# A change to a kernel

A Trainium2 kernel in raw Bass. Each change is traced through the code before it is run; then its result is given, and at the end why.

## The inputs

From the reference program:

~~~python
D_MODEL = 1024
BATCH = 1
SEQ = 512
DEPTH = 1
DA_HEADS = 8
DA_DH = 64
DA_QK = DA_HEADS * 2 * DA_DH
DA_V = DA_HEADS * 2 * DA_DH
DA_QBLOCK = 128
ROPE_THETA = 10000.0
GDN_HEADS = 8
GDN_DK = 128
GDN_DV = 128
GDN_QK = GDN_HEADS * GDN_DK
GDN_VW = GDN_HEADS * GDN_DV
GDN_CONV_DIM = 2 * GDN_QK + GDN_VW
CONV_K = 5
GDN_CHUNK = 64
N_EXPERTS = 16
EXPERT_FF = 2048
CAP_FACTOR = 2
NORM_EPS = 1e-6
IN_WIDTH = 2 * DA_QK + DA_V + GDN_CONV_DIM + GDN_VW + 4 * GDN_HEADS + 2 * D_MODEL
CHUNK = 64
BAND_PREV = 8
BAND = (BAND_PREV + 1) * CHUNK
REL_CLIP = 256
N_REL = REL_CLIP + CHUNK
W_A = D_MODEL // 2
HEAD_A = 64
H_A = W_A // HEAD_A
W_B = D_MODEL // 2
HEAD_B = 64
H_B = W_B // HEAD_B
DECAY_LORA = 64
A_LORA = 64
GATE_LORA = 128
D_FF = 4 * D_MODEL
ATT_COLS = 3 * W_A
RWKV_COLS = 3 * W_B + DECAY_LORA + A_LORA + GATE_LORA
GATE_COLS = 2 * D_MODEL
IN_COLS = ATT_COLS + RWKV_COLS + GATE_COLS
RMS_EPS = 1e-6
GN_EPS = HEAD_B * 1e-5
NEG_INF = -1e30
def setup_inputs(seed=0):
    out = dict(first_inputs(seed))
    for name, value in second_inputs(seed + 1).items():
        if name != "x":
            out[name + "_2"] = value
    return out
def setup_inputs(seed=0):
    import zlib
    import numpy as np
    out = dict(_drawn_inputs(seed))
    spreads = {}
    factors = {'gdn_norm_w': 3.597,
     'lambda_q1': 3.628,
     'lambda_k1': 8.0,
     'subln_w': 2.994,
     'norm2_w': 2.814,
     'lambda_k2': 2.856}
    for name, (base, spread) in spreads.items():
        noise = np.random.default_rng([zlib.crc32(name.encode()), seed]).standard_normal(out[name].shape)
        drawn = base * np.exp(spread * noise) if base else spread * noise
        out[name] = __import__('jax').numpy.asarray(drawn.astype(out[name].dtype))
    for name, factor in factors.items():
        out[name] = (out[name] * factor).astype(out[name].dtype)
    return out
~~~

## The kernel

This version passes the check below. Parts that the changes do not touch are left out, as marked.

~~~python
import math
from contextlib import ExitStack
import numpy as np
import concourse.bass as bass
from concourse import mybir
F32 = mybir.dt.float32
F32R = mybir.dt.float32r
ALU = mybir.AluOpType
ACT = mybir.ActivationFunctionType
AX = mybir.AxisListType
P = 128
T = 512
TC = T // P
D = 1024
DC = D // P
EPS = 1e-6
AH = 8
# ... lines 18 to 42 left out
for _name, _w in (("ident", P), ("ones", P), ("upto", P), ("from", P), ("cos", T), ("sin", T),
# ... lines 44 to 48 left out
def shape_constants():
# ... lines 50 to 54 left out
    put("ident", np.eye(P))
# ... lines 56 to 94 left out
CHAINS = (
# ... lines 96 to 113 left out
    "qk_proj 16, iv_c32_0 16, ro_logits 1, iv_c32_3 8, up_proj 32",
    "qk_rot 16, ab_turned 1, ro_turned 2, dn_proj 23",
    "v_proj 16, iv_c16_0 2, mo_gathered 18, eg2_proj 6",
    "ab_proj 2, b_qk 8, iv_c32_2 8, up_hi 32",
    "ab_cum 1, iv_rows0 16, mo_hturned 32, b_v 8, iv_c16_2 1, up_lo 32",
# ... lines 119 to 124 stand in the diff
    "gn_turned 16, iv_mm2 12",
    "gd_gram 16, r_proj 14",
    "ot_high 2, r_low 8",
    "sc_y0 8, s_rhs 4",
    "sc_y1 8, s_sa 4",
# ... lines 130 to 143 left out
    "qk_raw 16, ab_rows 1, ro_exp 1, m2_tanh 16",
# ... lines 145 to 149 left out
    "at_exp 64, iv_c32_1 16, mo_tanh 32, eg2_done 6, pn1_ln 2",
    "at_pt 32, iv_c16_1 2, mo_y 32, pn1_r 1",
    "an_sq 8, iv_rows1 16, mo_selt 16, pn1_sq 4",
# ... lines 153 to 180 left out
    "ab_t 2, iv_zero1 4, r_halves 7",
    "ab_abs 1, iv_pt1 8, r_prev 14",
    "ab_sp 2, iv_sel 2, r_shift 14",
    "ab_g 1, gd_neg 4, r_sig 9",
    "ab_gcc 2, gd_qdec 8, t_cum 4",
# ... lines 186 to 192 stand in the diff
    "at_pd 32, ro_slot 1, iv_rows3 8",
    "at_o 8, ro_pos 2, iv_low3 5",
    "ot_low 2, t_cs 8",
    "an_scaled 8, t_bonus 4",
    "pads 1, t_max 4",
    "gc_tap 96, mo_start 4",
    "gc_silu 24, mo_pair 15",
    "gn_ss 16, mo_sel 56",
    "gn_q 2, t_norm 4",
# ... lines 202 to 238 left out
M_X = (M_SMALL + 1846) // 8 * 8
# ... lines 240 to 244 left out
M_DYN = M_HI + 2 * SLOT
# ... lines 246 to 248 left out
def build_program(nc, a):
    ctx = ExitStack()
    with ctx:
        sbuf_at = (nc.sbuf_base + 127) // 128 * 128
        S = nc.alloc_sbuf_tensor_at("S", [P, M_END], F32, offset=sbuf_at)
        PS = ctx.enter_context(nc.psum_tensor("PS", [P, 8, 512], F32))
        sems = {}
        def sem(name):
            first = CHAIN_OF.get(name, (name, 0))[0]
            if first not in sems:
                sems[first] = ctx.enter_context(nc.semaphore(first))
            return sems[first]
        def count(name, value):
            return sem(name), value + CHAIN_OF.get(name, (name, 0))[1]
        def at(off, *shape):
            n = 1
            for s in shape:
                n *= s
            v = S[:, off:off + n]
            if len(shape) == 2:
                v = v.rearrange("p (a b) -> p a b", a=shape[0])
            elif len(shape) == 3:
                v = v.rearrange("p (a b c) -> p a b c", a=shape[0], b=shape[1])
            return v
# ... lines 273 to 290 left out
        def spread(col, n):
            return col.unsqueeze(2).to_broadcast([P, col.shape[1], n])
        def every(m, k):
            return m.unsqueeze(1).to_broadcast([P, k, m.shape[1]])
        def grid(v, k):
            return v.rearrange("p (a b) -> p a b", a=k)
        ident, ones = const("ident"), const("ones")
        X = at(M_X, TC, D)
# ... lines 299 to 322 left out
        GC = small(2, TC, 8)
# ... lines 324 to 330 left out
        GCT = diag[:, 0, :]
# ... lines 332 to 407 left out
        def norm_act(act, tag, ready, weight, first=None):
            act.activation(warm, eps, ACT.Ln).then_inc(sem(tag + "_ln"), 1)
            for tc in range(TC):
# ... lines 411 to 415 left out
                act.activation(HT[:, 2 * tc:2 * tc + 2, :], grid(X[:, tc, :], 2), ACT.Square,
                               accum_out=ss[:, tc:tc + 1]).then_inc(sem(tag + "_sq"), 1)
            act.wait_ge(*count(tag + "_sq", TC))
            act.activation(lnv, ss, ACT.Ln, bias=eps, scale=1.0 / D).then_inc(sem(tag + "_ln"), 1)
            act.wait_ge(*count(tag + "_ln", 2))
            act.activation(rs, lnv, ACT.Exp, scale=-0.5).then_inc(sem(tag + "_r"), 1)
# ... lines 422 to 425 left out
        def first_features_act(act):
# ... lines 427 to 431 left out
            for tc in range(TC):
                act.wait_ge(*count(f"x_in{tc}", 16))
                act.activation(SQ1[:, tc, :], X[:, tc, :], ACT.Square, accum_out=ss[:, tc:tc + 1]).then_inc(sem("n1_sq"), 1)
            act.wait_ge(*count("n1_sq", TC))
            act.activation(lnv, ss, ACT.Ln, bias=eps, scale=1.0 / D).then_inc(sem("n1_ln"), 1)
            act.wait_ge(*count("n1_ln", 2))
            act.activation(rs, lnv, ACT.Exp, scale=-0.5).then_inc(sem("n1_r"), 1)
        def first_features_pe(pe):
            pe.wait_ge(*count("ident_in", 16))
            for tc in range(TC):
                pe.wait_ge(*count(f"x_in{tc}", 16))
                for dc in range(DC):
                    mm = pe.transpose(PS[:, dc, block_of(tc)], X[:, tc, dc * P:(dc + 1) * P], ident)
# ... lines 445 to 462 left out
        def norm_dve(dve, tag):
            dve.wait_ge(*count(tag + "_r", 1))
            for tc in range(TC):
                dve.tensor_scalar(diag[:, tc, :], ident, rs[:, tc:tc + 1], None, ALU.mult)\
# ... lines 467 to 472 left out
        def paired(tc, dc):
            o = 256 * (dc // 2) + dc % 2
            return X[:, tc, o:256 * (dc // 2 + 1):2]
        def norm_pe(pe, tag):
            pe.wait_ge(*count(tag + "_dg", TC))
            for dc in range(DC):
                for tc in range(TC):
                    mm = pe.matmul(PS[:, norm_bank(tag, dc), tc * P:(tc + 1) * P], X[:, tc, dc * P:(dc + 1) * P],
                                   diag[:, tc, :], start=True, stop=True)
                mm.then_inc(sem(tag + "_tp"), 1)
        def keep_busy(pe, bank, n, width=256):
            for _ in range(n):
                pe.matmul(PS[:, bank, 0:width], ident, const("mask4")[:, 0:width], start=True, stop=True)
        def keep_warm(pe, bank, n):
            for _ in range(n):
                pe.matmul(PS[:, bank, 256:512], ident, const("mask4")[:, 0:256], start=True, stop=True)
# ... lines 489 to 531 left out
        OA = at(M_DYN + 12288, TC, D)
        A0 = M_DYN + 20480
        qk_raw = [at(A0 + o, T) for o in (0, 512, 2048, 2560)]
        qk_turned = at(A0 + 3072, 2, T)
        qk_tmp = at(A0 + 1024, 2, T)
# ... lines 537 to 543 stand in the diff
        coef = at(A0 + 6288, 32)
# ... lines 545 to 551 stand in the diff
        OT = QT
        QK = [QT[:, h, :] for h in range(8)] + [KT[:, h, :] for h in range(8)]
        A_STEPS = AH * TC
        A_SCALE = 64 ** -0.5
        def attention_pe(pe):
# ... lines 557 to 588 left out
            pe.wait_ge(*count("v_done", 8))
            pe.wait_ge(*count("ab_g", 1))
            pe.wait_ge(*count("ab_copied", 1))
            pe.matmul(PS[:, 4, 0:64], const("upto"), Gd.rearrange("p a b -> p (a b)"), start=True, stop=True)
            pe.matmul(PS[:, 4, 64:128], const("from"), Gd.rearrange("p a b -> p (a b)"), start=True, stop=True)
# ... lines 594 to 605 stand in the diff
                                   start=True, stop=True)
# ... lines 607 to 627 stand in the diff
                if s < A_STEPS:
# ... lines 629 to 635 stand in the diff
                if s >= 3:
                    values(s - 3)
            pe.wait_ge(*count("at_exp", 2 * A_STEPS))
        def heads_out_pe(pe):
            for h in range(AH):
# ... lines 641 to 643 left out
                for tc in range(TC):
                    mm = pe.transpose(PS[:, 4 + h % 2, tc * P:(tc + 1) * P], OA[:, tc, h * P:(h + 1) * P], ident)
                mm.then_inc(sem("an_turned"), 1)
        def attention_pool(pool):
            for kind, n in (("qk", 8), ("v", 4)):
# ... lines 649 to 654 stand in the diff
            act.wait_ge(*count("lam_sum", 1))
            act.activation(lam_e, lam_e, ACT.Exp).then_inc(sem("lam_exp"), 1)
            act.wait_ge(*count("ab_abs", 1))
            act.activation(nexp_a, row("a_log"), ACT.Exp).then_inc(sem("ab_exp"), 1)
            act.activation(tmp16b, tmp16, ACT.Exp, scale=-1.0).then_inc(sem("ab_exp"), 1)
            act.wait_ge(*count("ab_exp", 2))
            act.activation(tmp16b, tmp16b, ACT.Ln, bias=1.0).then_inc(sem("ab_ln"), 1)
            act.activation(BETA, ab[:, :, 16:32], ACT.Tanh, scale=0.5).then_inc(sem("ab_ln"), 1)
        def attention_act(act):
            for p in range(16):
                if p % 2 == 0 and p:
                    split_act(act, after(("qk", p // 2)) or ("v", 0))
# ... lines 667 to 678 stand in the diff
            for j in range(4):
                half, kh = divmod(j, 2)
                split_act(act, after(("v", j)) if j < 3 else ("g", 0, 0))
                if j == 2:
                    act.wait_ge(*count("ab_proj", 1))
# ... lines 684 to 692 left out
            act.activation(NEG_EG, GC, ACT.Exp).then_inc(sem("ab_decays"), 1)
            act.activation(GL, GLAST, ACT.Exp).then_inc(sem("ab_decays"), 1)
            act.wait_ge(*count("ab_kd", 2))
            act.activation(KD, KD, ACT.Exp).then_inc(sem("ab_decays"), 1)
            def exps(i):
                act.wait_ge(*count("at_negmax", i + 1))
# ... lines 699 to 732 stand in the diff
            split_act(act, ("g", 0, 1))
            act.wait_ge(*count("prepared", 4))
            for h in range(AH):
                act.wait_ge(*count("an_turned", h + 1))
# ... lines 737 to 740 left out
        def lambda_dve(dve):
# ... lines 742 to 750 left out
            dve.tensor_reduce(lam_e, lam_p, AX.X, ALU.add).then_inc(sem("lam_sum"), 1)
        def attention_dve(dve):
# ... lines 753 to 758 left out
            for p in range(16):
                dve.wait_ge(*count("qk_raw", p + 1))
                dve.tensor_tensor(QK[p], qk_raw[p % 4], const("cos"), ALU.mult).then_inc(sem("qk_cos"), 1)
# ... lines 762 to 788 left out
            dve.tensor_copy(GC[:, 0, :, :], cum[:, 0, :, 0:8]).then_inc(sem("ab_gcc"), 1)
            dve.tensor_copy(GC[:, 1, :, :], cum[:, 1, :, 8:16]).then_inc(sem("ab_gcc"), 1)
# ... lines 791 to 793 left out
            for d in range(2):
                dve.tensor_tensor(KD[:, d, :, :], GLAST[:, :, 8 * d:8 * d + 8], GC[:, d, :, :], ALU.subtract)\
                    .then_inc(sem("ab_kd"), 1)
            dve.wait_ge(*count("ab_decays", 1))
            dve.tensor_scalar(NEG_EG, NEG_EG, -1.0, None, ALU.mult).then_inc(sem("ab_done"), 1)
# ... lines 799 to 810 stand in the diff
                dve.wait_ge(*count("at_rcp", i + 1))
                dve.scalar_tensor_tensor(coef[:, i:i + 1], sums[:, i, 0:1], nlam, rcp[:, i, 1:2],
                                         ALU.mult, ALU.mult).then_inc(sem("at_coef"), 1)
                dve.wait_ge(*count("at_coef", i + 1))
                if i >= 2:
                    dve.wait_ge(*count("at_turned", i - 1))
                dve.scalar_tensor_tensor(pd[:, i % 2, :], pr[:, i % 2, 1, :], coef[:, i:i + 1], pr[:, i % 2, 0, :],
# ... lines 818 to 834 stand in the diff
                dve.tensor_tensor(o, o, spread(ors[:, :, h], P), ALU.mult).then_inc(sem("an_scaled"), 1)
        RAW = at(M_DYN, 12, T)
        TOK = at(M_DYN + 6144, 12, T)
        XTD = [at(M_DYN + 12288 + 2048 * d, HG, T) for d in range(2)]
# ... lines 839 to 854 left out
        def block_of(c):
            return slice(c * P, (c + 1) * P)
# ... lines 857 to 873 left out
        def write_select(pool, t):
            return pool.tensor_copy(select_rows(t).rearrange("p r (b j) -> p r b j", b=8),
                                    ident.rearrange("p (b r) -> p r b", r=HALF).unsqueeze(3)
                                    .to_broadcast([P, HALF, 8, HALF]))
# ... lines 878 to 1024 left out
        def inv_step_dve(dve, w, n, i):
# ... lines 1026 to 1033 left out
            dve.tensor_tensor(tmp, rows[:, :, s], w["W"][:, :, r:r + 1].to_broadcast([P, 16, m]), ALU.mult)\
# ... lines 1035 to 1037 left out
        def inv_wide_dve(dve, w, n):
            l = w["l"]
            dve.wait_ge(*count(f"iv_step{l}", 31 * (n + 1)))
            for i in range(2):
                dve.tensor_tensor(w["XT32"][:, :, HALF * i:HALF * i + HALF], w["W"],
                                  const("par")[:, i:i + 1].unsqueeze(2).to_broadcast([P, 16, HALF]), ALU.mult)\
# ... lines 1044 to 1078 left out
        def inv_lt_pool(pool, w, n):
            mask = const("lev_f" if w["forward"] else "lev_b")
            pool.tensor_tensor(units(w["LT"]), units(w["PT"]), mask.unsqueeze(1).unsqueeze(1).to_broadcast([P, HG, TC, P]), ALU.mult)\
# ... lines 1082 to 1088 left out
        def group_pe(pe, gr):
            def to_tokens(gi):
# ... lines 1091 to 1093 left out
                for c in range(TC):
                    mm = pe.transpose(PS[:, 2 + gi % 2, block_of(c)], RAW[:, gi % 12, block_of(c)], ident)
# ... lines 1096 to 1117 left out
        def turn_back_pe(pe, gr, places):
            for i in places:
                pe.wait_ge(*count("gn_scaled", 8 * gr + i + 1))
                if i == 0:
                    pe.wait_ge(*count("an_ot", AH))
# ... lines 1123 to 1125 left out
                for c in range(TC):
                    mm = pe.transpose(PS[:, 4 + i % 2, block_of(c)], TOK[:, BACK[i], block_of(c)], ident)
# ... lines 1128 to 1133 left out
        def group_act(act, gr):
# ... lines 1135 to 1142 left out
            for j in range(12):
# ... lines 1144 to 1158 left out
                if j == 11:
                    act.wait_ge(*count("gn_ss", 8 * (gr + 1)))
                    act.activation(rnorm_l, rnorm, ACT.Ln, bias=eps).then_inc(sem("gn_ln"), 1)
                    act.wait_ge(*count("gn_ln", gr + 1))
                    act.activation(rnorm, rnorm_l, ACT.Exp, scale=-0.5).then_inc(sem("gn_r"), 1)
# ... lines 1164 to 1166 left out
                for d, hl in {6: ((0, 0),), 7: ((0, 1), (0, 2)), 8: ((0, 3),), 9: ((1, 0), (1, 1)), 10: ((1, 2), (1, 3))}.get(j, ()):
                    act.wait_ge(*count("gd_neg", 2 * gr + d + 1))
                    for c in range(TC):
                        e = DE[d][:, hl, block_of(c)]
                        mm = act.activation(e, e, ACT.Exp, bias=NGC[:, d, c, HG * gr + hl:HG * gr + hl + 1])
# ... lines 1172 to 1180 left out
        def group_dve(dve, gr):
            def sum_squares(j):
                n = 8 * gr + j
                dve.wait_ge(*count("gn_sq", n + 1))
                dve.tensor_reduce(rnorm[:, j, :], grid(SQ[:, j % 2, :], TC), AX.X, ALU.add).then_inc(sem("gn_ss"), 1)
# ... lines 1186 to 1190 left out
            for j in range(12):
                gi = 12 * gr + j
                tile = 8 * (j // 4) + HG * gr + j % 4
                if j == 11:
                    sum_squares(7)
# ... lines 1196 to 1206 left out
                if 4 <= j < 11:
                    sum_squares(j - 4)
# ... lines 1209 to 1224 left out
        def beta_of(d, h):
            return BETA[:, :, 8 * d + h:8 * d + h + 1].to_broadcast([P, TC, P])
# ... lines 1227 to 1248 left out
        def heads_pe(pe, gr):
# ... lines 1250 to 1255 left out
            for i in range(2):
                pe.wait_ge(*count("gc_silu", 12 * gr + 11 + i))
                for c in range(TC):
                    mm = pe.transpose(PS[:, 6 + i, block_of(c)], RAW[:, 10 + i, block_of(c)], ident)
# ... lines 1260 to 1286 left out
        def heads_act(act, gr):
# ... lines 1288 to 1296 left out
            for d in range(2):
                act.wait_ge(*count(f"gd_erows{d}", 16 * (gr + 1)))
                act.activation(decayed(d), decayed(d), ACT.Exp).then_inc(sem("gd_eg"), 1)
# ... lines 1300 to 1451 left out
                        dve.tensor_copy(q["S"], PS[:, 4 * d + 3, :]).then_inc(sem(f"sc_state{d}"), 1)
                        continue
                    dve.tensor_tensor(grid(q["S"], HG), grid(q["S"], HG), beta_col(GL, d, c, gr), ALU.mult)\
                        .then_inc(sem(f"sc_faded{d}"), 1)
                    dve.wait_ge(*count(f"sc_faded{d}", 2 * gr + s))
                    dve.tensor_tensor(q["S"], q["S"], PS[:, 4 * d + 3, :], ALU.add).then_inc(sem(f"sc_state{d}"), 1)
# ... lines 1458 to 1473 left out
        def head_norms_act(act, gr):
# ... lines 1475 to 1477 left out
            for hl in range(HG):
                act.activation(ZN[gr][:, hl, :], OG[:, HG * gr + hl, :], ACT.Square).then_inc(sem("zn_sq"), 1)
            split_act(act, ("z", 1) if gr else ("g", 1, 1))
            for hl in range(HG):
                act.wait_ge(*count("zn_sum", HG * gr + hl + 1))
                act.activation(ZN[gr][:, hl, :], PS[:, 2 + hl, :], ACT.Ln, bias=eps, scale=1.0 / P).then_inc(sem("zn_ln"), 1)
            for hl in range(HG):
                act.wait_ge(*count("zn_ln", (HG + 1) * gr + 1 + hl + 1))
                act.activation(ZN[gr][:, hl, :], ZN[gr][:, hl, :], ACT.Exp, scale=-0.5).then_inc(sem("zn_r"), 1)
# ... lines 1487 to 1540 left out
        OTL = at(M_DYN, AH, T)
        OTH = [at(M_DYN + (14336 if h < 4 else 10240) + T * h, T) for h in range(AH)]
# ... lines 1543 to 1573 left out
        def merge_pe(pe):
# ... lines 1575 to 1595 left out
            def turn(half, tc):
# ... lines 1597 to 1604 left out
                for dc in range(4):
                    mm = pe.transpose(PS[:, n % 2, block_of(dc)], paired(tc, 4 * half + dc), ident)
# ... lines 1607 to 1636 left out
        def merge_act(act):
# ... lines 1638 to 1658 left out
            for tc in range(TC):
# ... lines 1660 to 1662 left out
                act.activation(SQ2, X[:, tc, :], ACT.Square, accum_out=ss[:, tc:tc + 1]).then_inc(sem("n2_sq"), 1)
            act.wait_ge(*count("n2_sq", TC))
            act.activation(lnv, ss, ACT.Ln, bias=eps, scale=1.0 / D).then_inc(sem("n2_ln"), 1)
            act.wait_ge(*count("n2_ln", 2))
            act.activation(rs, lnv, ACT.Exp, scale=-0.5).then_inc(sem("n2_r"), 1)
        def merge_dve(dve):
# ... lines 1669 to 1699 left out
            for half in range(2):
                for tc in range(TC):
                    dve.wait_ge(*count("out_proj", 8 * half + 4 + tc + 1))
                    xs = X[:, tc, 512 * half:512 * half + 512]
# ... lines 1704 to 1851 left out
        def moe_loads(eng):
# ... lines 1853 to 1861 left out
            eng.dma_start(NORMF, a["rows"][0].unsqueeze(0).to_broadcast([P, D])).then_inc(sem("router_in"), 16)
# ... lines 1863 to 1871 left out
        def router_pe(pe):
            pe.wait_ge(*count("ro_aff", 1))
            for tc in range(TC):
                mm = pe.transpose(PS[0:NE, 3, tc * P:(tc + 1) * P], AFF[:, tc, :], ident)
# ... lines 1876 to 1878 left out
            for tc in range(TC):
                mm = pe.transpose(PS[:, 3, tc * NE:(tc + 1) * NE], CUM[0:NE, tc * P:(tc + 1) * P], ident[0:NE, 0:NE])
            mm.then_inc(sem("ro_turned"), 1)
        def router_act(act):
            act.wait_ge(*count("ro_shift", 1))
            act.activation(AFF, LOG, ACT.Exp).then_inc(sem("ro_exp"), 1)
        def router_dve(dve):
# ... lines 1886 to 1889 left out
            dve.tensor_reduce(rmax, LOG, AX.X, ALU.max).then_inc(sem("ro_max"), 1)
# ... lines 1891 to 1893 left out
            dve.tensor_reduce(rsum, AFF, AX.X, ALU.add).then_inc(sem("ro_sum"), 1)
# ... lines 1895 to 1897 left out
            dve.tensor_tensor(AFF, AFF, spread(rrec, NE), ALU.mult).then_inc(sem("ro_aff"), 1)
# ... lines 1899 to 1915 left out
            dve.tensor_copy(POS.rearrange("p e t -> p t e"), grid(PS[:, 3, 0:TC * NE], TC)).then_inc(sem("ro_pos"), 1)
            dve.wait_ge(*count("ro_pos", 1))
# ... lines 1918 to 1930 left out
        def experts_pe(pe):
# ... lines 1932 to 1962 left out
            def turn_down(i, e):
                for g in range(2):
# ... lines 1965 to 1967 left out
                    for t in range(4):
                        mm = pe.transpose(PS[:, n % 2, t * P:(t + 1) * P], HTOK2[n % 2][:, t:T:4], ident)
# ... lines 1970 to 1992 left out
            def last_scatter():
# ... lines 1994 to 2004 left out
                for dc in (6, 7):
                    for tc in range(TC):
                        mm = pe.transpose(PS[:, dc, block_of(tc)], X[:, tc, block_of(dc)], ident)
                    mm.then_inc(sem("n3_tp"), 1)
            def first_turns(tc):
                pe.wait_ge(*count("mo_acc", 8 * (PAIRS - 1) + 2 * (tc + 1)))
                for dc in range(6):
                    mm = pe.transpose(PS[:, dc, block_of(tc)], X[:, tc, block_of(dc)], ident)
                    if tc == TC - 1:
                        mm.then_inc(sem("n3_tp"), 1)
            def body(i):
# ... lines 2016 to 2022 left out
                for b, sel in enumerate((SELW, SELW2)):
                    for tc in range(TC):
                        mm = pe.transpose(PS[:, b, tc * P:(tc + 1) * P], sel[:, tc, :], ident)
# ... lines 2026 to 2039 left out
            pe.wait_ge(*count("ro_pos", 1))
# ... lines 2041 to 2080 left out
        def experts_dve(dve):
# ... lines 2082 to 2104 left out
            def body(i):
# ... lines 2106 to 2117 left out
                for e in range(2):
# ... lines 2119 to 2133 left out
                    if e == 0 and is_first(i):
                        dve.wait_ge(*count("mo_used", FIRST))
                        for tc in range(TC):
                            dve.tensor_copy(ACCX[:, tc, :], X[:, tc, :]).then_inc(sem("mo_start"), 1)
                        dve.wait_ge(*count("mo_start", TC))
            select(0, None, None)
            dve.tensor_scalar(AFH.rearrange("p e t -> p t e"), AFF, 0.5, None, ALU.mult).then_inc(sem("ro_pos"), 1)
            dve.wait_ge(*count("ro_pos", 2))
# ... lines 2142 to 2144 left out
            for m in range(8):
                dve.wait_ge(*count("mo_scattered", 8 * (PAIRS - 1) + m + 1))
                s = slice(512 * (m % 2), 512 * (m % 2) + 512)
                dve.tensor_tensor(X[:, m // 2, s], ACCX[:, m // 2, s], PS[:, 6 + m % 2, :], ALU.add).then_inc(sem("mo_acc"), 1)
        SQF = at(E0 + 4096, D)
        XW = [at(o, D) for o in (E0 + 5120, E0 + 7168, M_DYN, M_DYN + 1024)]
        def weighted_rows_pool(pool, tc):
# ... lines 2152 to 2156 left out
            pool.tensor_tensor(XW[tc], X[:, tc, :], NORMF, ALU.mult).then_inc(sem("n3_w"), 1)
        def final1_act(act):
            def squares(tc):
                act.wait_ge(*count("mo_acc", 8 * (PAIRS - 1) + 2 * (tc + 1)))
                if tc:
                    act.wait_ge(*count("f1_sq", tc))
                act.activation(SQF, X[:, tc, :], ACT.Square, accum_out=ss[:, tc:tc + 1]).then_inc(sem("f1_sq"), 1)
            def weighted_squares(tc):
                act.wait_ge(*count("n3_w", tc + 1))
                act.activation(XW[tc], XW[tc], ACT.Square, accum_out=ss3[:, tc:tc + 1]).then_inc(sem("n3_sq"), 1)
            act.activation(warm, eps, ACT.Ln).then_inc(sem("f1_ln"), 1)
            squares(0)
            split2_act(act, ("qk", 0))
            squares(1)
# ... lines 2171 to 2175 left out
            for tc in (2, 3):
                squares(tc)
                weighted_squares(tc)
            act.wait_ge(*count("f1_sq", TC))
            act.activation(lnv, ss, ACT.Ln, bias=eps, scale=1.0 / D).then_inc(sem("f1_ln"), 1)
            act.wait_ge(*count("n3_v", 1))
            act.activation(lnv3, lnv3, ACT.Ln, bias=eps2, scale=1.0 / D).then_inc(sem("n3_ln"), 1)
            act.wait_ge(*count("n3_ln", 1))
            act.activation(rs, lnv3, ACT.Exp, scale=-0.5).then_inc(sem("n3_r"), 1)
            act.wait_ge(*count("f1_ln", 2))
            act.activation(rs1, lnv, ACT.Exp, scale=-0.5).then_inc(sem("f1_r"), 1)
# ... lines 2187 to 2193 left out
        def block1_rows_dve(dve):
            dve.wait_ge(*count("f1_r", 1))
            for tc in range(TC):
                dve.scalar_tensor_tensor(X[:, tc, :], X[:, tc, :], rs1[:, tc:tc + 1], NORMF, ALU.mult, ALU.mult)\
# ... lines 2198 to 2216 left out
        full, part, rows2 = (DC, 256), (4, 256), (2, D)
# ... lines 2218 to 2222 left out
        MERGE2_SRC = ((a["proj_a_2"], 0, part), (a["proj_b_2"], 0, part),
# ... lines 2224 to 2299 left out
        def bias_dve(dve):
# ... lines 2301 to 2303 left out
            dve.tensor_copy(e[:, 0:255], r[:, 0:1].to_broadcast([H2, 255])).then_inc(sem("ext_set"), 1)
            dve.tensor_copy(e[:, 575:TOE], r[:, N_REL - 1:N_REL].to_broadcast([H2, TOE - 575])).then_inc(sem("ext_set"), 1)
# ... lines 2306 to 2330 left out
        def band_pe(pe):
# ... lines 2332 to 2355 left out
            def turn(u):
# ... lines 2357 to 2360 left out
                for d in range(2):
                    for kc in range(tc + 1):
                        mm = pe.transpose(PS[:, 4 + d, block_of(kc)], SB[:, u % 4, d, block_of(kc)], ident)
                mm.then_inc(sem("b_turned"), 1)
            def values(u):
# ... lines 2366 to 2369 left out
                for d in range(2):
                    h = 2 * m + d
                    for kc in range(tc + 1):
                        mm = pe.matmul(PS[64 * d:64 * d + 64, 6, block_of(tc)], V2[:, kc, 64 * h:64 * h + 64],
                                       PT2[:, u % 2, d, block_of(kc)], start=(kc == 0), stop=(kc == tc))
# ... lines 2375 to 2404 left out
        def band_act(act):
# ... lines 2406 to 2414 left out
            def exps(u):
                act.wait_ge(*count("b_negmax", u + 1))
                for d in range(2):
                    w = SB[:, u % 4, d, 0:P * (BAND[u][1] + 1)]
                    act.activation(w, w, ACT.Exp, bias=nm2[:, 2 * u + d:2 * u + d + 1],
                                   accum_out=sm2[:, 2 * u + d:2 * u + d + 1]).then_inc(sem("b_exp"), 1)
# ... lines 2421 to 2426 left out
            def output(m):
                act.wait_ge(*count("b_pv", TC * (m + 1)))
                act.activation(YAT[:, m, :], PS[:, 6, :], ACT.Copy).then_inc(sem("b_yat"), 1)
            act.wait_ge(*count("x2_kept", 16))
            for s in range(UNITS2 + 4):
                if s >= 8 and s % TC == 0:
                    output(s // TC - 2)
# ... lines 2434 to 2445 left out
            output(3)
        def band_dve(dve):
# ... lines 2448 to 2457 left out
            for u, (m, tc) in enumerate(BAND):
# ... lines 2459 to 2463 left out
                dve.scalar_tensor_tensor(SB[:, u % 4, :, 0:n], PS[:, b:b + 2, 0:n], A_SCALE, TB[:, 2 * m:2 * m + 2, o:o + n],
                                         ALU.mult, ALU.add).then_inc(sem("b_biased"), 1)
                dve.wait_ge(*count("b_biased", u + 1))
                dve.tensor_reduce(nm2[:, 2 * u:2 * u + 2], SB[:, u % 4, :, 0:n], AX.X, ALU.max, negate=True)\
# ... lines 2468 to 2499 left out
        def turn_pe(pe, n, src):
            if n >= 2:
                pe.wait_ge(*count("t_tok", n - 1 if n < 4 else n))
            for tc in range(TC):
                mm = pe.transpose(PS[:, turned_bank(n), block_of(tc)], src[:, block_of(tc)], ident)
# ... lines 2505 to 2556 left out
        def shift_act(act):
            def gates(m):
                for w, (dst, bias) in enumerate(((LW, s_w0h), (AG, s_a0h))):
                    act.wait_ge(*count("r_low", 2 * m + w + 1))
                    act.activation(dst[:, m, :], PS[:, 4 + 2 * w + m % 2, :], ACT.Tanh, bias=bias[:, m:m + 1], scale=0.5)\
                        .then_inc(sem("r_gates"), 1)
            def key_squares(m):
# ... lines 2564 to 2567 left out
                act.activation(KSQ[m], FR[:, 4 + m, :], ACT.Square, scale=vec("k_k", m)).then_inc(sem("t_sq"), 1)
            def exps(m):
                act.wait_ge(*count("t_cs", 2 * (m + 1)))
                act.activation(KH[:, m, :], CS[m], ACT.Exp, scale=-1.0).then_inc(sem("t_exps"), 1)
                act.activation(LW[:, m, :], LW[:, m, :], ACT.Exp).then_inc(sem("t_exps"), 1)
            for i in range(14):
# ... lines 2574 to 2595 left out
                if i == 8:
# ... lines 2597 to 2599 left out
                    for m in range(4):
                        act.wait_ge(*count("t_ln", m + 1))
                        act.activation(PS[:, 4 + m, :], PS[:, 4 + m, :], ACT.Exp, scale=-0.5, bias=s_c30).then_inc(sem("t_rn"), 1)
                    for m in range(4):
                        act.activation(AR[m][:, :, 1, :], grid(CS[m], TC), ACT.Exp).then_inc(sem("t_exps"), 1)
                if i == 9:
                    act.wait_ge(*count("t_ends", 12))
                    act.activation(e_mid, cmid, ACT.Exp).then_inc(sem("t_ends_exp"), 1)
                    act.activation(e_end, cend, ACT.Exp).then_inc(sem("t_ends_exp"), 1)
                    act.activation(e_rest, e_rest, ACT.Exp).then_inc(sem("t_ends_exp"), 1)
# ... lines 2610 to 2855 left out
        def state_pe(pe):
            heads = [(h, h // 2, h % 2) for h in range(H2)]
            def values(c, bank, part, first, last):
                for h, m, d in heads:
                    mm = pe.matmul(PS[:, bank + d, 64 * m:64 * m + 64], SCO[:, part, h, block_of(c)],
                                   VT[:, c, 64 * h:64 * h + 64], start=(first and h < 2), stop=(last and h >= 6))
                return mm
            def states(c, bank, part, first):
                for h, m, d in heads:
                    s = slice(64 * d, 64 * d + 64)
                    mm = pe.matmul(PS[:, bank + d, 64 * m:64 * m + 64], AR[m][s, c, part, :],
# ... lines 2867 to 2917 left out
        def state_dve(dve):
            def col(t, c):
                return spread(t[:, :, c], 64)
            def bonus_values(half):
# ... lines 2922 to 2924 left out
                dve.tensor_tensor(o, v, bon[:, :, h].unsqueeze(3).to_broadcast([P, TC, 4, 64]), ALU.mult)\
# ... lines 2926 to 2931 left out
            def spreads(c):
# ... lines 2933 to 2935 left out
                dve.tensor_reduce(gm[:, g], y, AX.X, ALU.add).then_inc(sem("g_step"), 1)
# ... lines 2937 to 2941 left out
                dve.tensor_reduce(gv[:, g], SQS, AX.X, ALU.add).then_inc(sem("g_var"), 1)
# ... lines 2943 to 2988 left out
        def rout_act(act):
            act.activation(warm, eps, ACT.Ln).then_inc(sem("g_ln"), 1)
            act.wait_ge(*count("g_var", TC))
            act.activation(gl_, gv, ACT.Ln, bias=s_gneps, scale=1.0 / 64).then_inc(sem("g_ln"), 1)
            act.wait_ge(*count("g_ln", 2))
            act.activation(gv, gl_, ACT.Exp, scale=-0.5).then_inc(sem("g_ln"), 1)
# ... lines 2995 to 3073 left out
        def merge2_act(act):
# ... lines 3075 to 3077 left out
            for k in range(4):
                for m in (2, 3):
                    for name in ahead.get((k, m), ()):
                        split2_act(act, name)
                    for j in range(2):
                        g, gate = 8 * (m - 2) + 2 * k + j, MG_T[:, 2 * (m - 2) + j, :]
                        act.wait_ge(*count("m2_scaled", 4 * k + 2 * (m - 2) + j + 1))
                        act.activation(gate, gate, ACT.Tanh, scale=0.5, bias=s_gbh[:, g:g + 1]).then_inc(sem("m2_tanh"), 1)
# ... lines 3086 to 3136 left out
        def post_square_act(act, tag, U, tc):
            if tc:
                act.wait_ge(*count(tag + "_sq", tc))
            act.activation(SQJ, rows_of(U, tc), ACT.Square, accum_out=ss[:, tc:tc + 1]).then_inc(sem(tag + "_sq"), 1)
        def post_norm_act(act, tag):
            act.wait_ge(*count(tag + "_sq", TC))
            act.activation(lnv, ss, ACT.Ln, bias=eps, scale=1.0 / D).then_inc(sem(tag + "_ln"), 1)
            act.wait_ge(*count(tag + "_ln", 2))
            act.activation(rs, lnv, ACT.Exp, scale=-0.5).then_inc(sem(tag + "_r"), 1)
# ... lines 3146 to 3213 left out
        def ffn_act(act):
# ... lines 3215 to 3221 left out
            act.activation(lnv, ss, ACT.Ln, bias=eps, scale=1.0 / D).then_inc(sem("n4_ln"), 1)
            act.wait_ge(*count("n4_ln", 2))
            act.activation(rs, lnv, ACT.Exp, scale=-0.5).then_inc(sem("n4_r"), 1)
# ... lines 3225 to 3237 left out
            for tc in range(TC):
# ... lines 3239 to 3244 left out
                act.activation(lnv[:, c], ss[:, c], ACT.Ln, bias=eps, scale=1.0 / D).then_inc(sem("pn2_ln"), 1)
                act.wait_ge(*count("pn2_ln", 2 * tc - 2))
                act.activation(rs[:, c], lnv[:, c], ACT.Exp, scale=-0.5).then_inc(sem("pn2_r"), 1)
# ... lines 3248 to 3327 left out
        def block2_sp(sp):
            sp.wait_ge(*count("mo_used", 24 * PAIRS))
            for n, (src, shape, done, value) in enumerate(loads2):
# ... lines 3331 to 3365 left out
                if n == where2[("o", 3)]:
                    sp.wait_ge(*count("m2_proj", 26))
                    sp.dma_start(S[:, M_X:M_X + TC * D], x2_dram).then_inc(sem("x2_back"), 16)
                    sp.dma_start(ROWM, a["rows"][1].unsqueeze(0).to_broadcast([P, D])).then_inc(sem("x2_back"), 16)
                if n == where2[("d", 0)]:
                    sp.wait_ge(*count("pn1_x", TC))
                    sp.dma_start(ROWF, a["rows"][2].unsqueeze(0).to_broadcast([P, D])).then_inc(sem("rowf_in"), 16)
# ... lines 3373 to 3376 left out
            for tc in range(TC):
                sp.wait_ge(*count("pn2_x", tc + 1))
                sp.dma_start(out_v[:, tc, :], X[:, tc, :]).then_inc(sem("stored"), 16)
# ... lines 3380 to 3382 left out
        def _(sp):
            first = list(where)
            sp.dma_start(slot_of(first[0]), loads[0][0]).then_inc(sem("w_loaded0"), 16)
            sp.dma_start(ident, a["shape_constants"][:, 0:P]).then_inc(sem("ident_in"), 16)
            x_v = a["x"][0].rearrange("(tc p) d -> p tc d", p=P)
            for tc in range(TC):
                sp.dma_start(X[:, tc, :], x_v[:, tc, :]).then_inc(sem(f"x_in{tc}"), 16)
# ... lines 3390 to 3393 left out
            sp.dma_start(row("lam"), lv.unsqueeze(0).to_broadcast([P, 256])).then_inc(sem("small_in"), 16)
            sp.dma_start(S[:, M_ROWS:M_ROWS + 32], a["dt_a"].unsqueeze(0).to_broadcast([P, 32])).then_inc(sem("small_in"), 16)
# ... lines 3396 to 3398 left out
            for n, (src, done, value) in enumerate(loads):
# ... lines 3400 to 3404 left out
                if n == where[("g", 0, 2)]:
                    sp.wait_ge(*count("ext_set", 3))
                    sp.dma_start(toe_dram.rearrange("h (p x) -> h p x", p=P)[:, :, 0:TOE],
                                 EXT[0:H2, :].unsqueeze(1).to_broadcast([H2, P, TOE])).then_inc(sem("ext_out"), 16)
                    sp.wait_ge(*count("ab_rows", 1))
                    for d in range(2):
                        rows = gct_dram[32 * d:32 * d + 32, :].rearrange("(h c) t -> c h t", c=TC)
                        sp.dma_start(rows, GCT[32 * d:32 * d + 32, :]).then_inc(sem("gct_out"), 16)
# ... lines 3413 to 3440 left out
                if n == where[("o", 1)]:
                    sp.wait_ge(*count("mg_proj", 32))
                    sp.dma_start(X, a["x"][0].rearrange("(tc p) d -> p tc d", p=P)).then_inc(sem("x_back"), 16)
# ... lines 3444 to 3519 left out
~~~

## The check

Each version is built for the chip and then run in the instruction-level simulator with its race detector on. The run must end, and the outputs must be finite and agree with the reference within bounds. A version can fail by a data race, a semaphore race, a deadlock, NaN or inf, wrong values, a read of memory that it has not written, or a refusal by the build. The simulator fills memory that was never written with NaN and refuses most reads of bytes that still belong to an earlier tile. The race detector takes semaphore waits and drains, with what follows from them, as order. Queue order serves between TensorE's matmuls and transposes, except in the row-tile case below; on another engine it does not order a compute instruction's write after an earlier compute instruction's read, whatever the distance. It also counts as data races, when nothing orders them, two engines on one PSUM bank and 32-partition quadrant, reads included; two matmuls from different row tiles of one tiling mode into one bank and quadrant; and two Pool instructions in which different Q7 cores both read or both write the same 16 partitions, the cores being counted from each operand's start partition. A wait on an engine's compute instruction covers its earlier compute instructions. Most reads of SBUF or PSUM bytes last written under another tensor's name are refused, padding included.

## Change 1, to the kernel above

~~~diff
--- before.py
+++ after.py
@@ -119,6 +119,7 @@
     "at_scores 32, iv_step0 62, mo_used 192, iv_step3 31",
     "at_turned 32, iv_wide0 8, mo_turned 8",
     "at_pv 32, iv_mm0 24, mo_scattered 64, iv_mm3 12",
+    "an_ss 8",
     "an_turned 8, iv_low0 10, b_scores 16, iv_rows2 8",
     "gp_proj 24, b_turned 16, iv_step2 31",
     "gt_turned 24, b_pv 16, iv_wide2 4",
@@ -186,7 +187,7 @@
     "ab_gc 1, gd_rows0 32, t_kk 4",
     "ab_kd 2, gd_erows0 32, t_kp 8",
     "ab_done 2, t_ends 12",
-    "at_max 32, gd_rows1 32, ro_aff 1",
+    "gd_rows1 32, ro_aff 1",
     "at_negmax 32, gd_erows1 32, ro_round 9",
     "at_rcp 32, ro_top 8, iv_asm3 10",
     "at_coef 32, ro_mask 3, iv_diag3 6",
@@ -537,7 +538,6 @@
         pr = at(A0 + 2048, 2, 2, T)
         pd = at(A0 + 4096, 2, T)
         pT = at(A0 + 5120, 2, T)
-        mx = at(A0 + 6144, 4, 2)
         nmx = at(A0 + 6152, 4, 2)
         sums = at(A0 + 6160, 32, 2)
         rcp = at(A0 + 6224, 32, 2)
@@ -545,7 +545,7 @@
         oss = at(A0 + 6320, TC, 8)
         oln = at(A0 + 6352, TC, 8)
         ors = at(A0 + 6384, TC, 8)
-        osq = at(A0 + 6416, TC, P)
+        osq = [at(o, TC, P) for o in (A0 + 6416, A0)]
         WAB2 = at(A0 + 5120, DC, 64)
         WABH, WABL = WAB2[:, :, 0:32], WAB2[:, :, 32:64]
         ABR = at(A0 + 5632, T)
@@ -594,12 +594,12 @@
             pe.matmul(PS[:, 4, 128:192], ones, Gd.rearrange("p a b -> p (a b)"), start=True, stop=True)\
                 .then_inc(sem("ab_cum"), 1)
             def scores(i):
-                h, qc, b = i // TC, i % TC, 2 * (i % 2)
+                h, qc, b = i // TC, i % TC, 2 * (i % 3)
                 if i == 0:
                     pe.wait_ge(*count("qk_done", 16))
                     pe.wait_ge(*count("qk_sin", 16))
-                if i >= 2:
-                    pe.wait_ge(*count("at_exp", 2 * (i - 1)))
+                if i >= 3:
+                    pe.wait_ge(*count("at_exp", 2 * (i - 2)))
                 for t in range(2):
                     s = slice(64 * t, 64 * t + 64)
                     mm = pe.matmul(PS[:, b + t, :], QT[s, h, qc * P:(qc + 1) * P], KT[s, h, :],
@@ -607,21 +607,20 @@
                 mm.then_inc(sem("at_scores"), 1)
             def turn(i):
                 pe.wait_ge(*count("at_pd", i + 1))
-                if i < 2:
-                    pe.wait_ge(*count("ab_done", 2))
-                    pe.wait_ge(*count("ab_rows", 1))
-                else:
-                    pe.wait_ge(*count("at_pt", i - 1))
+                if i:
+                    pe.wait_ge(*count("at_pt", i))
                 for kc in range(TC):
-                    mm = pe.transpose(PS[:, 4 + i % 2, kc * P:(kc + 1) * P], pd[:, i % 2, kc * P:(kc + 1) * P], ident)
+                    mm = pe.transpose(PS[:, 6, kc * P:(kc + 1) * P], pd[:, i % 2, kc * P:(kc + 1) * P], ident)
                 mm.then_inc(sem("at_turned"), 1)
             def values(i):
                 h, qc = i // TC, i % TC
                 pe.wait_ge(*count("at_pt", i + 1))
-                if qc == 0 and h >= 2:
-                    pe.wait_ge(*count("at_o", h - 1))
+                if i == 0:
+                    pe.wait_ge(*count("ab_rows", 1))
+                if qc == 0 and h:
+                    pe.wait_ge(*count("at_o", h))
                 for kc in range(TC):
-                    mm = pe.matmul(PS[:, 6 + h % 2, qc * P:(qc + 1) * P], pT[:, i % 2, kc * P:(kc + 1) * P],
+                    mm = pe.matmul(PS[:, 7, qc * P:(qc + 1) * P], pT[:, i % 2, kc * P:(kc + 1) * P],
                                    V[:, kc, h * P:(h + 1) * P], start=(kc == 0), stop=(kc == TC - 1))
                 mm.then_inc(sem("at_pv"), 1)
             for s in range(A_STEPS + 3):
@@ -629,7 +628,7 @@
                     scores(s)
                 if s == 1:
                     pe.wait_ge(*count("ab_gc", 1))
-                    pe.transpose(PS[0:64, 4, 192:320], GC.rearrange("p d c h -> p (d c h)"), ident)\
+                    pe.transpose(PS[0:64, 7, 0:P], GC.rearrange("p d c h -> p (d c h)"), ident)\
                         .then_inc(sem("ab_turned"), 1)
                 if 2 <= s <= A_STEPS + 1:
                     turn(s - 2)
@@ -649,6 +648,12 @@
                 for j in range(n):
                     split_pool(pool, (kind, j))
             split_pool(pool, ("g", 0, 0))
+            for h in range(AH):
+                pool.wait_ge(*count("at_o", h + 1))
+                if h >= 2:
+                    pool.wait_ge(*count("an_ss", h - 1))
+                o = OA[:, :, h * P:(h + 1) * P]
+                pool.tensor_tensor(osq[h % 2], o, o, ALU.mult).then_inc(sem("an_sq"), 1)
             pool.wait_ge(*count("an_scaled", AH))
             split_pool(pool, ("g", 0, 1))
         def rates_act(act):
@@ -667,12 +672,13 @@
                 act.wait_ge(*count("qk_proj", p + 1))
                 if p >= 4:
                     act.wait_ge(*count("qk_cos", p - 3))
-                act.activation(qk_raw[p % 4], PS[:, p % 4, :], ACT.Copy).then_inc(sem("qk_raw"), 1)
+                part = A_SCALE if p < 8 else 1.0
+                act.activation(qk_raw[p % 4], PS[:, p % 4, :], ACT.Copy, scale=part).then_inc(sem("qk_raw"), 1)
                 if p >= 2:
                     act.wait_ge(*count("qk_sin", p - 1))
                 for k in range(4):
                     mm = act.activation(qk_turned[quadrant(k), p % 2, :], PS[quadrant(k ^ 1), p % 4, :], ACT.Copy,
-                                        scale=1.0 if k % 2 else -1.0)
+                                        scale=part if k % 2 else -part)
                 mm.then_inc(sem("qk_rot"), 1)
             act.wait_ge(*count("wab_in", 16))
             act.activation(r32(WABH), wab, ACT.Copy).then_inc(sem("wab_high"), 1)
@@ -699,34 +705,24 @@
                 if i >= 2:
                     act.wait_ge(*count("at_pd", i - 1))
                 for t in range(2):
-                    act.activation(pr[:, i % 2, t, :], PS[:, 2 * (i % 2) + t, :], ACT.Exp,
-                                   bias=nmx[:, i % 4, t:t + 1], scale=A_SCALE,
+                    act.activation(pr[:, i % 2, t, :], PS[:, 2 * (i % 3) + t, :], ACT.Exp,
+                                   bias=nmx[:, i % 4, t:t + 1],
                                    accum_out=sums[:, i, t:t + 1]).then_inc(sem("at_exp"), 1)
             def copy_turned(i):
                 act.wait_ge(*count("at_turned", i + 1))
                 if i >= 2:
                     act.wait_ge(*count("at_pv", i - 1))
-                act.activation(pT[:, i % 2, :], PS[:, 4 + i % 2, :], ACT.Copy).then_inc(sem("at_pt"), 1)
-            def squares(h):
-                act.wait_ge(*count("at_o", h + 1))
-                if h:
-                    act.wait_ge(*count("an_sq", h))
-                for tc in range(TC):
-                    mm = act.activation(osq[:, tc, :], OA[:, tc, h * P:(h + 1) * P], ACT.Square, accum_out=oss[:, tc, h:h + 1])
-                mm.then_inc(sem("an_sq"), 1)
+                act.activation(pT[:, i % 2, :], PS[:, 6, :], ACT.Copy).then_inc(sem("at_pt"), 1)
             for s in range(A_STEPS + 2):
                 if s < A_STEPS:
                     exps(s)
                 if s == 1:
                     act.wait_ge(*count("ab_turned", 1))
-                    act.activation(GCT[0:64, :], PS[0:64, 4, 192:320], ACT.Copy).then_inc(sem("ab_rows"), 1)
+                    act.activation(GCT[0:64, :], PS[0:64, 7, 0:P], ACT.Copy).then_inc(sem("ab_rows"), 1)
                 if s >= 2:
                     copy_turned(s - 2)
-                if s >= 9 and (s - 9) % TC == 0:
-                    squares((s - 9) // TC)
             act.activation(warm, eps, ACT.Ln).then_inc(sem("an_ln"), 1)
-            squares(AH - 1)
-            act.wait_ge(*count("an_sq", AH))
+            act.wait_ge(*count("an_ss", AH))
             act.activation(oln, oss, ACT.Ln, bias=eps, scale=1.0 / P).then_inc(sem("an_ln"), 1)
             act.wait_ge(*count("an_ln", 2))
             act.activation(ors, oln, ACT.Exp, scale=-0.5).then_inc(sem("an_r"), 1)
@@ -799,12 +795,9 @@
             dve.tensor_scalar(NGC, GC, -1.0, None, ALU.mult).then_inc(sem("ab_done"), 1)
             dve.wait_ge(*count("lam_diff", 2))
             def maxima(i):
-                b = 2 * (i % 2)
+                b = 2 * (i % 3)
                 dve.wait_ge(*count("at_scores", i + 1))
-                dve.tensor_reduce(mx[:, i % 4, :], PS[:, b:b + 2, :], AX.X, ALU.max).then_inc(sem("at_max"), 1)
-                dve.wait_ge(*count("at_max", i + 1))
-                dve.tensor_scalar(nmx[:, i % 4, :], mx[:, i % 4, :], -A_SCALE, None, ALU.mult)\
-                    .then_inc(sem("at_negmax"), 1)
+                dve.tensor_reduce(nmx[:, i % 4, :], PS[:, b:b + 2, :], AX.X, ALU.max, negate=True).then_inc(sem("at_negmax"), 1)
             def mix(i):
                 dve.wait_ge(*count("at_exp", 2 * (i + 1)))
                 dve.reciprocal(rcp[:, i, :], sums[:, i, :]).then_inc(sem("at_rcp"), 1)
@@ -818,17 +811,23 @@
                                          ALU.mult, ALU.add).then_inc(sem("at_pd"), 1)
             def output(h):
                 dve.wait_ge(*count("at_pv", TC * (h + 1)))
-                dve.tensor_tensor(OA[:, :, h * P:(h + 1) * P], grid(PS[:, 6 + h % 2, :], TC),
+                dve.tensor_tensor(OA[:, :, h * P:(h + 1) * P], grid(PS[:, 7, :], TC),
                                   rcp[:, TC * h:TC * h + TC, 0:1].to_broadcast([P, TC, P]), ALU.mult)\
                     .then_inc(sem("at_o"), 1)
+            def sum_squares(h):
+                dve.wait_ge(*count("an_sq", h + 1))
+                dve.tensor_reduce(oss[:, :, h], osq[h % 2], AX.X, ALU.add).then_inc(sem("an_ss"), 1)
             for s in range(A_STEPS + 2):
+                if s >= 7 and (s - 7) % TC == 0:
+                    output((s - 7) // TC)
                 if s >= 2:
                     mix(s - 2)
                 if s < A_STEPS:
                     maxima(s)
-                if s >= 8 and (s - 8) % TC == 0:
-                    output((s - 8) // TC)
+                if s >= 9 and (s - 9) % TC == 0:
+                    sum_squares((s - 9) // TC)
             output(AH - 1)
+            sum_squares(AH - 1)
             dve.wait_ge(*count("an_r", 1))
             for h in range(AH):
                 o = OA[:, :, h * P:(h + 1) * P]
~~~

### Trace

1. Hunks in order.
 - Chains: new single-name chain `an_ss 8`; `at_max 32` leaves the front of its chain, so `gd_rows1` now leads it.
 - Buffers: `mx` removed; `osq` becomes two [P, 4, 128] buffers, at A0+6416 and at A0.
 - PE: `scores` uses pair `2 * (i % 3)` (banks 0-5), `turn` bank 6, `values` bank 7; the waits change; the GC transpose moves from bank 4 to bank 7.
 - Pool: eight squarings `osq[h % 2] = o * o`, incrementing `an_sq`.
 - ACT: `part` scales Q; `exps` loses `scale`; `copy_turned` reads bank 6; `squares` goes; the final wait is on `an_ss`.
 - DVE: `maxima` is one negated reduce; `output` reads bank 7 and comes first in its trip; `sum_squares` is new.

2. Chains. Removing `at_max` shifts `gd_rows1` and `ro_aff` down by 32, and `count` and `sem` both look names up in CHAIN_OF. No printed line still names `at_max`. `an_sq` shares a semaphore with `iv_rows1`, and its incrementer moves from ACT to Pool. Could an `iv_rows1` increment satisfy an `an_sq` wait? The DVE waits `an_sq` 8 in `sum_squares(7)` and then increments `an_ss`; ACT waits `an_ss` 8 before `an_ln`, `an_r` and `an_scaled`, and the inverse work is after that. Ordered. The count is still 8, one per head. One more semaphore is allocated; the Trainium skill's overview gives 256 per core, and the total cannot be formed from the printed lines.

3. Score banks. scores(0), (1), (2), (3) use banks 0/1, 2/3, 4/5, 0/1. scores(3) waits `at_exp` 2, both exps of step 0. exps(0) itself waited `at_negmax` 1, so the DVE read is done too. Middle: scores(16) uses pair 2*(16%3)=2 and waits `at_exp` 28, exps(13), and 13%3=1 is the same pair. Last: scores(31), pair 2, waits 58, exps(28), 28%3=1. Closed.

4. scores(2) is the first writer of banks 4 and 5 and has no `at_exp` wait. Bank 4 holds the cumulative sums. Are their readers finished? At s=1 the PE waits `ab_gc` 1, ahead of scores(2) in its queue. The lines defining `cum` and `GLAST`, and the one incrementing `ab_gc`, are left out. The earlier code wrote bank 4, partitions 0-63, behind that same wait, and the reads (the GC copies among them) are 128-partition operations; a read outstanding after `ab_gc` would have been a bank conflict there and that version passed. So `ab_gc` covers every reader of bank 4. Bank 5's last earlier readers can be only v or ab work, and the PE waited `v_done` 8, `ab_g` and `ab_copied` before the sums.

5. Bank 7 transpose at s=1. It writes PS[0:64, 7, 0:128]; GC flattens to 2*4*8=64 columns, so the output is 64x128, in bounds. Earlier readers are behind the same `v_done`/`ab_copied` waits. ACT reads it into GCT and increments `ab_rows`. values(0) waits `ab_rows` 1 before it writes bank 7. Closed.

6. Bank 6. turn(0) writes it first. turn(i) waits `at_pt` i, which is copy_turned(i-1), the only reader. turn(31) waits 31. The removed `ab_done` wait guarded bank 4/5 reuse and protected nothing that `turn` now touches; `at_pd` from the DVE queue covers the earlier DVE work anyway. `pd[i%2]` is still protected by the mix wait `at_turned` i-1, and `pT[i%2]` by `at_pv` i-1.

7. Bank 7 across heads. values(4) waits `at_o` 1, the read of head 0; values(28) waits `at_o` 7. Each column block starts with `start=True`; the Trainium skill's PSUM page says `first_mm` clears bits and not data over the bank, and the preceding blocks are complete, so their sums stay.

8. Does the single bank deadlock? PE trip s: scores(s), turn(s-2), values(s-3). DVE trip 7 begins with output(0), needing `at_pv` 4 = values(3) in PE trip 6. Before it PE needs `at_exp` 8 for scores(6), and for turn(4) `at_pd` 5 = mix(4) in DVE trip 6, plus `at_pt` 4 = copy_turned(3) in ACT trip 5. All precede. In PE trip 7 turn(5) needs mix(5), DVE trip 7 after output(0); then values(4) needs `at_o` 1 and `at_pt` 5, copy_turned(4) in ACT trip 6. ACT exps(7) needs maxima(7), later in DVE trip 7, none of which needs values(4). No cycle. Trips 7, 11, ..., 31 give heads 0-6; head 7 follows the loop with `at_pv` 32, from PE trip 34. Its values(28) waits `at_o` 7, from DVE trip 31. Closed.

9. Pool squares. sum_squares(0) at DVE trip 9 waits `an_sq` 1; Pool needs `at_o` 1 from trip 7. For h=2 Pool waits `an_ss` 1, trip 9. For h=7 it waits `an_ss` 6, trip 29, while `at_o` 8 comes after the loop. Before this loop Pool does `split_pool(("g", 0, 0))`; its waits are left out, but ACT splits the same name before its first exps, so that load does not depend on attention. No cycle appears. Operands are SBUF only, legal for GpSimd; both inputs and output span partitions 0-127, so each core keeps its own partitions.

10. The new `osq[1]` covers A0..A0+512, the place of `qk_raw[0]`. Earlier readers: the `qk_cos` multiply on the DVE, and ACT writes which that multiply waited for. Pool's first write there waits `at_o` 2, a later DVE instruction, which covers them. pr starts at A0+2048, so no overlap; osq[0] ends at A0+6928, as before. Next users: ACT goes through `an_ss` 8, Pool's reuse follows, and DVE is the last reader, at `sum_squares(7)`. A DMA in the left-out SP lines that lands at A0 early would conflict; nothing printed does so.

11. Same-engine hazards. `output` reads rcp[4h..4h+3]; mix(4h+3) ran in trip 4h+5 and waited `at_rcp`. `nmx[i%4]` is rewritten by maxima(i+4) after mix(i+2) waited `at_exp` 2(i+3), past exps(i). OA scaling on the DVE waits `an_r`, which follows `an_ss` 8 and so every Pool read. `oss` is written by DVE, read by ACT after `an_ss` 8. In-order.

12. Numbers. The first eight QK entries are QT, so p<8 scales Q alone. Both the raw copy and the turned copy carry `part`, so cos and sin terms both scale by 0.125, a power of two. The exponent was 0.125*s - 0.125*max and is the same. `negate=True` with ALU.max matches the use in `band_dve`, shape [P, 2] from [P, 2, 512]. Sum of squares over 128 columns equals the old accumulator. `rates_act` and lambda are untouched.

13. After the loop. `at_exp` 64 precedes `heads_out_pe`, whose banks 4/5 were last read by exps(29) (29%3=2). Bank 6's last read is covered by values(31) waiting `at_pt` 32, bank 7's by `an_scaled` behind `at_o` 8. Closed.

14. Weighing. No fault is found. The riskiest access is scores(2) over the sums in bank 4, closed by `pe.wait_ge(*count("ab_gc", 1))`; the residual doubt is a left-out user of A0..A0+512. Forecast: it should pass.

Verdict before the run: it passes the check (chance of passing: 84 in 100).

### Result

The version passed the check.

## Why change 1 passed

A near version failed with a data race:

~~~text
PsumBankConflict: PSUM bank conflict (core 0): PE WRITE(PS) and the earlier DVE READ(PS) both use PSUM bank 7, partitions 0-31, and nothing orders them: the earlier instruction is DVE instruction #106 and engine PE is only synchronized with DVE instructions through #104.
[cut]
~~~

From that version to this one:

~~~diff
--- before.py
+++ after.py
@@ -193,5 +193,5 @@
     "at_coef 32, ro_mask 3, iv_diag3 6",
     "at_pd 32, ro_slot 1, iv_rows3 8",
-    "at_o 32, ro_pos 2, iv_low3 5",
+    "at_o 8, ro_pos 2, iv_low3 5",
     "ot_low 2, t_cs 8",
     "an_scaled 8, t_bonus 4",
@@ -618,6 +618,6 @@
                 if i == 0:
                     pe.wait_ge(*count("ab_rows", 1))
-                if i >= TC:
-                    pe.wait_ge(*count("at_o", i - TC + 1))
+                if qc == 0 and h:
+                    pe.wait_ge(*count("at_o", h))
                 for kc in range(TC):
                     mm = pe.matmul(PS[:, 7, qc * P:(qc + 1) * P], pT[:, i % 2, kc * P:(kc + 1) * P],
@@ -650,5 +650,5 @@
             split_pool(pool, ("g", 0, 0))
             for h in range(AH):
-                pool.wait_ge(*count("at_o", TC * (h + 1)))
+                pool.wait_ge(*count("at_o", h + 1))
                 if h >= 2:
                     pool.wait_ge(*count("an_ss", h - 1))
@@ -810,8 +810,8 @@
                 dve.scalar_tensor_tensor(pd[:, i % 2, :], pr[:, i % 2, 1, :], coef[:, i:i + 1], pr[:, i % 2, 0, :],
                                          ALU.mult, ALU.add).then_inc(sem("at_pd"), 1)
-            def output(i):
-                h, qc = i // TC, i % TC
-                dve.wait_ge(*count("at_pv", i + 1))
-                dve.tensor_scalar(OA[:, qc, h * P:(h + 1) * P], PS[:, 7, block_of(qc)], rcp[:, i, 0:1], None, ALU.mult)\
+            def output(h):
+                dve.wait_ge(*count("at_pv", TC * (h + 1)))
+                dve.tensor_tensor(OA[:, :, h * P:(h + 1) * P], grid(PS[:, 7, :], TC),
+                                  rcp[:, TC * h:TC * h + TC, 0:1].to_broadcast([P, TC, P]), ALU.mult)\
                     .then_inc(sem("at_o"), 1)
             def sum_squares(h):
@@ -819,14 +819,13 @@
                 dve.tensor_reduce(oss[:, :, h], osq[h % 2], AX.X, ALU.add).then_inc(sem("an_ss"), 1)
             for s in range(A_STEPS + 2):
+                if s >= 7 and (s - 7) % TC == 0:
+                    output((s - 7) // TC)
                 if s >= 2:
                     mix(s - 2)
                 if s < A_STEPS:
                     maxima(s)
-                if s >= 4:
-                    output(s - 4)
                 if s >= 9 and (s - 9) % TC == 0:
                     sum_squares((s - 9) // TC)
-            output(A_STEPS - 2)
-            output(A_STEPS - 1)
+            output(AH - 1)
             sum_squares(AH - 1)
             dve.wait_ge(*count("an_r", 1))
~~~

Bank 7 is where it could most easily have broken. Change 1 puts every head's value products there, where the kernel before it alternated `PS[:, 6 + h % 2, ...]`. One DVE read per head, `output(h)`, covers the whole bank. It starts after `at_pv` reaches `TC * (h + 1)`, so all four blocks of the head are written. `pe.wait_ge(*count("at_o", h))` under `if qc == 0 and h:` then holds the next head's first write until that read is done. PE and DVE thus take turns on the bank.

The near version emptied bank 7 block by block. `output(i)` read one block after `at_pv` `i + 1`, while `values(i)` waited on `at_o` only from `i >= TC`, and then only for `i - TC + 1`, the earlier read of the same block. `values(i + 1)` could therefore write its block while `output(i)` read another. The deciding rule, from the check and the Trainium skill's PSUM page, is bank and quadrant, not address.

The message fits: PE's last wait on a DVE instruction before the write was `at_pd`, in `turn`, and in that DVE order `maxima`, then `output`, follow the `at_pd` producer, which gives #104 and #106. The pair is likely `values(1)` and `output(0)`; the message gives the engines, the bank, the partitions and DVE instruction numbers, but no function names.

On a chip. No chip run of this version is shown, and a pass in the simulator leaves that open.

The trace in hindsight. The forecast was right. Step 7 decided it: `values(4)` waits `at_o` 1 and `values(28)` waits `at_o` 7; step 8 showed that these whole-head waits form no cycle, with `output(0)` needing only `at_pv` 4 from PE trip 6. The last step ranked `scores(2)` on bank 4 as riskiest; the near run shows bank 7 was the tighter place. Step 4 inferred the bank 4 readers from the earlier version's pass and guessed those of bank 5; step 5 assumed bank 7's earlier readers; steps 9 and 10 touched left-out lines. The pass settles in the simulator the doubts about banks 4, 5 and 7 and about A0 to A0+512.

To carry over. When a change folds a two-bank PSUM rotation into one bank, check that every read by another engine is ordered against writes to any block of that bank and quadrant, not only against the reuse of the same block.
